# A change to a kernel

A Trainium2 kernel in raw Bass. Each change is traced through the code before it is run; then its result is given, and at the end why.

## The inputs

From the reference program:

~~~python
D_MODEL = 1024
BATCH = 1
SEQ = 1024
DEPTH = 2
N_MIXERS = 3
POOL_WINDOWS = (2, 4, 8, 16)
POOL_GROUPS = len(POOL_WINDOWS)
POOL_GROUP_DIM = D_MODEL // POOL_GROUPS
SGU_CHUNK = 128
SGU_WIDTH = D_MODEL
SGU_HEAD_DIM = 128
SGU_HEADS = SGU_WIDTH // SGU_HEAD_DIM
MLA_HEADS = 16
MLA_Q_LORA = 256
MLA_KV_LORA = 128
MLA_NOPE = 128
MLA_ROPE = 64
MLA_V = 128
ROPE_THETA = 10000.0
Q_BLOCK = 128
D_FF = 4 * D_MODEL
RMS_EPS = 1e-6
LN_EPS = 1e-5
MAX_POS_OFFSET = 4096
N_POOL_LAYERS = len(range(0, DEPTH, N_MIXERS))
N_SGU_LAYERS = len(range(1, DEPTH, N_MIXERS))
N_MLA_LAYERS = len(range(2, DEPTH, N_MIXERS))
DEPTH_2 = 1
GRID_W = 64
HEAD_DIM = 64
D_MIX = D_MODEL
A_HEADS = 8
A_KV_HEADS = 2
B_HEADS = 8
A_WIDTH = A_HEADS * HEAD_DIM
A_KV_WIDTH = A_KV_HEADS * HEAD_DIM
B_WIDTH = B_HEADS * HEAD_DIM
SPLITS = (A_WIDTH, A_KV_WIDTH, A_KV_WIDTH, A_WIDTH, B_WIDTH, B_WIDTH, B_WIDTH, B_WIDTH)
D_IN = sum(SPLITS)
AXIS_DIM = HEAD_DIM // 2
ROPE_PAIRS = AXIS_DIM // 2
def setup_inputs(seed=0):
    out = dict(first_inputs(seed))
    for name, value in second_inputs(seed + 1).items():
        if name != "x":
            out[name + "_2"] = value
    return out
def setup_inputs(seed=0):
    import zlib
    import numpy as np
    out = dict(_drawn_inputs(seed))
    spreads = {}
    factors = {'sgu_ln_g': 4.222,
     'sgu_ln_b': 8.0,
     'sgu_b_s': 2.808,
     'norm_gain_2': 8.0,
     'q_norm_a_2': 8.0,
     'k_norm_a_2': 8.0,
     'na_rpb_2': 35.89,
     'final_norm_gain_2': 7.776}
    for name, (base, spread) in spreads.items():
        noise = np.random.default_rng([zlib.crc32(name.encode()), seed]).standard_normal(out[name].shape)
        drawn = base * np.exp(spread * noise) if base else spread * noise
        out[name] = __import__('jax').numpy.asarray(drawn.astype(out[name].dtype))
    for name, factor in factors.items():
        out[name] = (out[name] * factor).astype(out[name].dtype)
    return out
~~~

## The kernel

This version passes the check below. Parts that the changes do not touch are left out, as marked.

~~~python
import concourse.bass as bass
import numpy as np
from concourse import mybir
F32 = mybir.dt.float32
F32R = mybir.dt.float32r
ALU = mybir.AluOpType
ACT = mybir.ActivationFunctionType
AX_X = mybir.AxisListType.X
P = 128
S = 1024
D = 1024
KT = D // P
NH = 2
H = S // NH
F = 4 * D
UC = 256
UNIT = KT * UC
CHUNKS = F // UC
FT = UC // P
MODS = 6 * KT
STAGES = 4
A_BANKS, D_BANKS = 2, 4
WINDOWS = (2, 4, 8, 16)
HD = 64
QT = S // P
GRID = 64
# ... lines 27 to 62 left out
    def add(self, **more):
        for name, k in more.items():
            self.n[name] += k
# ... lines 66 to 85 left out
def reach(eng, sem, count):
    if not isinstance(count, int) or count > 0:
        eng.wait_ge(sem, count)
def build(nc, x_in, cols_in, const_in, ada_w, pool_w, sgu_in, sgu_ws, sgu_bs, sgu_out, w1, w2,
          rope_in, mask_in, w_in2, rpb, w_out2, out):
    top = [(nc.sbuf_base + 31) // 32 * 32]
    def sb(name, shape, dt=F32, at=None):
        size = 4 * int(np.prod(shape[1:]))
        where = top[0] if at is None else at
        if at is None:
            top[0] += (size + 31) // 32 * 32
        assert where + size <= nc.sbuf_usable_end, name
        return nc.alloc_sbuf_tensor_at(name, shape, dt, offset=where)
    cols = sb("cols", [P, NCOLS])
    const = sb("const", [P, NCONST])
    ones = sb("ones", [P, P])
    epsc = sb("epsc", [P, 3])
    root = sb("root", [P, 1])
    c_act = sb("c_act", [P, KT])
    mod = sb("mod", [P, 2, MODS])
    gain = sb("gain", [P, 5, KT])
    pg = sb("pg", [P, KT])
    std = sb("std", [P, 4])
# ... lines 109 to 113 left out
    X = sb("X", [P, KT, S])
    h_at = top[0]
    Hhi = sb("Hhi", [P, KT, S], F32R)
    Hlo = sb("Hlo", [P, KT, S], F32R)
    m_at = top[0]
    Mhi = sb("Mhi", [P, 2, FT, S], F32R)
    Mlo = sb("Mlo", [P, 2, FT, S], F32R)
    Whi = sb("Whi", [P, 2, UNIT], F32R)
    Wlo = sb("Wlo", [P, 2, UNIT], F32R)
    stage = sb("stage", [P, STAGES, UNIT])
# ... lines 124 to 143 left out
    PW = sb("PW", [P, UNIT], at=acc_at)
    PO = sb("PO", [P, KT, S], at=h_at + 4 * KT * S)
    XSQ = sb("XSQ", [P, 2, S], at=t_at)
    PAD = 16
    PH = sb("PH", [P, 2, PAD + S], at=m_at + 4 * H)
# ... lines 149 to 154 stand in the diff
    KX = nc.dram_tensor("k_heads", (2, 12, HD, S), F32).ap()
    VX = nc.dram_tensor("v_heads", (12, S, 2, HD), F32).ap()
    NF, NI = 14 * GRID, 9 * GRID
    BX = nc.dram_tensor("position_bias", (8, P, NF + NI), F32).ap()
    OH = sb("OH", [P, SLOTS, H], F32R, at=m_at)
    OL = sb("OL", [P, SLOTS, H], F32R, at=m_at + 4 * SLOTS * H)
    TA3 = sb("TA3", [P, 3, H], at=x_at + 20 * S)
    rope = sb("rope", [P, 2, S], at=acc_at)
    QN = sb("QN", [P, 2, H], at=x_at + 8 * S)
# ... lines 164 to 174 left out
    bias = sb("bias", [P, 2, NF + NI], at=m_at + 32 * S)
    mask = sb("mask", [P, NF + NI], at=m_at + 32 * S + 8 * (NF + NI))
    SC = sb("biased", [P, 2, NI], at=t_at + 10 * S)
    PE_ = sb("probs", [P, 2, S], at=t_at)
# ... lines 179 to 187 left out
    PS_ALL = nc.alloc_psum_tensor("banks", [P, 8, H], F32)
    A, Dn, B6, B7 = PS_ALL[:, 0:2, :], PS_ALL[:, 2:6, :], PS_ALL[:, 6, :], PS_ALL[:, 7, :]
    SB_, TP, OB = PS_ALL[:, 0:4, :], PS_ALL[:, 4:6, :], PS_ALL[:, 6:8, :]
    def col(name):
        a, b = COLS[name]
        return cols[:, a:b]
# ... lines 194 to 196 left out
    def half(hf):
        return slice(hf * H, (hf + 1) * H)
    def stats(hf):
        return (B6, A[:, 1, :])[hf]
    def pair_of(hf, v):
        return stats(hf)[:, 0:8].rearrange("p (t v) -> p v t", v=2)[:, v, :]
    def tile(order, i):
        return (i // KT, i % KT) if order == "down" else (i % 4 // 2, 2 * (i // 4) + i % 2)
    def sums(order, hf):
        return SUM if order == "down" or hf == 0 else SUM2
    def adds(order, i):
        return sum(1 <= tile(order, n)[1] < KT - 1 for n in range(i + 1))
    def complete(order, hf):
        return KT * (hf + 1) if order == "down" else 14 + 2 * hf
# ... lines 211 to 218 stand in the diff
    cols_loaded, const_loaded = sem("cols_loaded"), sem("const_loaded")
    x_loaded = [sem(f"x_loaded{k}") for k in range(KT)]
    stage_in = [sem(f"stage_filled{i}") for i in range(STAGES)]
    unit_done = sem("unit_done")
    w_hi = sem("weight_hi")
    a_ready, a_free = sem("a_ready"), sem("a_free")
    d_ready, d_free = sem("d_ready"), sem("d_free")
    tb_ready = sem("tb_ready")
    ta_ready = sem("ta_ready")
    hi_done, lo_done = sem("hi_done"), sem("lo_done")
    sq_done, sum_done, stat_done = sem("square_done"), sem("sum_done"), sem("stat_done")
    g_sq_ready = sem("g_sq_ready")
    std_ready, both_ready, std1_ready = sem("std_ready"), sem("both_ready"), sem("std1_ready")
# ... lines 232 to 237 stand in the diff
    ada_half, ada_sum, mod_done = sem("ada_half"), sem("ada_sum"), sem("mod_done")
    dve_own, c_ready, set_ready = sem("dve_own"), sem("c_ready"), sem("set_ready")
# ... lines 240 to 263 left out
    def src_in(w, c):
        return w.rearrange("(k p) n -> p k n", p=P)[:, :, bass.ds(c * UC, UC)]
    def src_w2(l, c):
        return w2[l].rearrange("(q p) n -> p q n", p=P)[:, bass.ds(c * FT, FT), :]
    def src_ada(l, cc, q):
        return ada_w[l].rearrange("(k p) n -> p k n", p=P)[:, 2 * q:2 * q + 2, bass.ds(cc * D, D)]
# ... lines 270 to 287 left out
    def walk(eng, parts):
        do = {**dict.fromkeys(STEPS, nothing), **parts}
        T = Tally()
        def ada(l, cc, q):
# ... lines 292 to 296 left out
        def split(src, kind=None):
# ... lines 298 to 316 left out
        def norm(which, order="down"):
# ... lines 318 to 320 left out
        A4 = dict(a=4, t=4, h=4)
        D16 = dict(d=16)
        def count_norm(dual=False):
# ... lines 324 to 332 stand in the diff
                step("up", nxt, A4, par, first)
            def down(par, nxt, ahead=4):
                step("down", nxt, D16, mod[:, l, 5 * KT:6 * KT], par, ahead)
            def passes(first, count, with_ada):
# ... lines 337 to 367 left out
        T.add(sp=1)
# ... lines 369 to 386 left out
        T.add(h=2 * KT)
# ... lines 388 to 395 left out
        T.add(sp=1)
        norm(4)
        ahead = [src_in(w_in2, c) for c in range(1, 13)] + [src_in(w_out2, c) for c in range(4)] + [LOADED] * 2
        for T.lead in range(2):
            do["ahead"](T, ahead[T.lead])
        T.lead = 2
# ... lines 402 to 406 left out
        T.add(c=-1)
        do["v_a"](T)
        T.add(a=2)
        do["vals"](T, 0, P, P)
        stores("vals", 0, P, P)
        T.add(c=1, d=8, o=8, ol=8)
# ... lines 413 to 433 left out
        T.add(h=2 * KT)
# ... lines 435 to 438 left out
        T.add(x=2 * KT)
# ... lines 440 to 442 left out
    def load_head(eng, T, kind, i, e, what, ahead=0):
# ... lines 444 to 460 left out
        if what == "q":
            src = QX[:, bass.ds(head, 1), :, :].rearrange("s h p n -> s (h p) n")
        else:
            src = KX["kh kl".split().index(what), bass.ds(kv, 1), :, :].broadcast_to([2, HD, S])
        for s in range(2):
            eng.dma_start(buffer[s * HD:(s + 1) * HD, e, :].bitcast(F32), src[s]).then_inc(qk_loaded[e], 16)
# ... lines 467 to 469 left out
    with block:
        @block.sync
        def _(sync):
            def load(T, src):
                if src is LOADED:
                    return
                s = (T.n["u"] + T.lead) % STAGES
                reach(sync, unit_done, T("u", 1 - STAGES + T.lead))
                sync.dma_start(stage[:, s, :].rearrange("p (a n) -> p a n", a=src.shape[1]),
                               src).then_inc(stage_in[s], 16)
            def start(T):
                sync.dma_start(cols[:], cols_in).then_inc(cols_loaded, 16)
            def opening(T):
                for k in range(KT):
# ... lines 484 to 493 stand in the diff
            def spill(T):
                if T("sp") == 1:
                    sync.wait_ge(x_back_first, 16 * FT)
                    sync.wait_ge(x_back, 16 * (KT - FT))
                for k in range(KT):
                    sync.wait_ge(d_free, T("d", KT + k + 1 - 16))
                    sync.dma_start(x_saved[k * P:(k + 1) * P, :], X[:, k, :]).then_inc(x_stored, 16)
            def spatial(T):
                sync.wait_ge(unit_done, T("u"))
                sync.wait_ge(mod_done, T("mod"))
# ... lines 504 to 506 left out
            def resplit(T):
                sync.wait_ge(x_stored, 16 * KT * T("sp"))
                for k in range(KT):
                    sync.wait_ge(lo_done, T("h", KT + k + 1))
                    sync.dma_start(X[:, k, :], x_saved[k * P:(k + 1) * P, :]).then_inc(x_back_first if k < FT else x_back, 16)
            def store(T, i, n_dma, lo, pairs):
# ... lines 513 to 515 left out
                for dst, src in pairs:
                    sync.dma_start(dst, src).then_inc(slot_stored[(T.n["o"] + i) % SLOTS], 16)
# ... lines 518 to 570 left out
            def position_bias(h):
                for par in range(2):
                    for row, n, at in ((1 - par, 14, 0), (3 - par, 9, NF)):
                        src = bass.AP(rpb.tensor, (h * 15 + row) * 127 + 63, [[127, n], [-1, GRID], [1, GRID]])
# ... lines 575 to 580 left out
            def rotation(T):
                sync.wait_ge(d_free, T("d"))
                sync.wait_ge(mod_done, T("mod"))
                sync.dma_start(rope[:], rope_in.rearrange("c p n -> p c n")).then_inc(rope_loaded, 16)
            def finish(T):
                sync.wait_ge(d_free, T("d"))
                for hf in range(NH):
                    for k in range(KT):
                        reach(sync, x_scaled, T("x", KT * hf + k + 1 - 16))
                        sync.dma_start(out[k * P:(k + 1) * P, half(hf)], X[:, k, half(hf)]).then_inc(out_done, 16)
                sync.wait_ge(out_done, 16 * KT * NH)
# ... lines 592 to 596 left out
        def _(pool):
            def start(T):
                nc.gpsimd.memset(ones[:], 1.0).then_inc(set_ready, 1)
                nc.gpsimd.memset(epsc[:, 0:1], EPS).then_inc(set_ready, 1)
                nc.gpsimd.memset(epsc[:, 1:2], LN_EPS).then_inc(set_ready, 1)
                nc.gpsimd.memset(epsc[:, 2:3], EPS * EPS).then_inc(set_ready, 1)
# ... lines 603 to 622 left out
            def constant_term():
                pool.wait_ge(const_loaded, 16)
# ... lines 625 to 627 left out
                nc.gpsimd.tensor_tensor(window[:], window[:], ones[:, 0:4], ALU.subtract).then_inc(own_window, 1)
                pool.wait_ge(own_window, 6)
                pool.wait_ge(mod_done, 1)
                nc.gpsimd.tensor_tensor(shift[:].rearrange("p (g d) -> p g d", d=2),
                                        mod[:, 0, 0:KT].rearrange("p (g d) -> p g d", d=2),
                                        window[:].rearrange("p (g d) -> p g d", d=1).broadcast_to([P, 4, 2]),
                                        ALU.mult).then_inc(shift_ready, 1)
            def pool_weights_lo():
                pool.wait_ge(pool_w_loaded, 16)
                pool.wait_ge(w_hi, 1)
# ... lines 638 to 646 stand in the diff
                pool.wait_ge(hi_done, n + 1)
                nc.gpsimd.tensor_tensor(Hlo[:, k, :], PG[:, n % 2, :], Hhi[:, k, :].bitcast(F32),
                                        ALU.subtract).then_inc(lo_done, 1)
            def pool_pairs(n):
                k = pooled_tile(n)
                x = PH[:, n % 2]
                pool.wait_ge(tb_ready, 2 * n + 2)
                nc.gpsimd.tensor_tensor(PO[:, k, 1:S], x[:, PAD:PAD + S - 1], x[:, PAD + 1:PAD + S],
# ... lines 655 to 660 stand in the diff
                for n in range(6):
                    pooled_lo(n)
                pool_pairs(6)
# ... lines 664 to 674 left out
            def down(T, gate, par, ahead, then=None):
# ... lines 676 to 696 left out
            def scale(T, u, kind):
                pool.wait_ge(rd_done, T("v", u + 1))
                pool.sem_inc(sums_seen, 1)
                row = PE_[:, u % 2, 0:width(kind, u)]
                nc.gpsimd.tensor_scalar(out=row, in0=row, scalar1=rden[:, u % 4:u % 4 + 1], scalar2=1.0,
                                        op0=ALU.mult, op1=ALU.mult).then_inc(probs_scaled, 1)
            def mask_bias(T, e, part, ahead=0):
# ... lines 704 to 707 left out
                nc.gpsimd.tensor_tensor(bias[:, e, at], bias[:, e, at], mask[:, at], ALU.add).then_inc(bias_masked, 1)
# ... lines 709 to 745 left out
            def attend_end(T):
                pool.wait_ge(mixed_done, T("vg", -3))
                scale(T, -2, "B")
                pool.wait_ge(probs_scaled, T("v", -1))
                gated(T, -3, KT - 1)
                pool.wait_ge(mixed_done, T("vg", -2))
                scale(T, -1, "B")
# ... lines 753 to 759 stand in the diff
        def _(act):
            def start(T):
                act.wait_ge(cols_loaded, 16)
                nc.scalar.activation(c_act[:], col("c"), ACT.Silu).then_inc(c_ready, 1)
            def split(T, src):
                s = T.n["u"] % STAGES
                act.wait_ge(stage_in[s], T.fill() * 16)
                reach(act, a_ready, T("a"))
                reach(act, d_ready, T("d"))
                nc.scalar.activation(Whi[:, T.n["w"] % 2, :], stage[:, s, :], ACT.Copy).then_inc(w_hi, 1)
            def square(T, order, i, dual=False, flip=0):
# ... lines 771 to 774 left out
                elif dual:
                    act.wait_ge(stat_done, T("st", i - 1))
                else:
                    last_hf, last_k = tile(order, i - 2)
                    if last_k == KT - 1:
                        act.wait_ge(stat_done, T("st", 2 * last_hf + 2))
                    else:
                        act.wait_ge(sum_done, T("s", adds(order, i - 1 if last_k == 0 else i - 2)))
                nc.scalar.activation(SQ[:, i % 2, :], X[:, k ^ flip, half(hf)], ACT.Square).then_inc(sq_done, 1)
            def deviation(T, order, hf, dual=False):
                act.wait_ge(set_ready, 6)
                act.wait_ge(stat_done, T("st", complete(order, hf) if dual else 2 * hf + 2))
                reach(act, rstd_own, T("n", hf))
                if dual:
                    nc.scalar.activation(std1[:, hf, :], pair_of(hf, 0), ACT.Sqrt, scale=1.0 / D,
                                         bias=epsc[:, 0:1]).then_inc(std1_ready, 1)
                    act.wait_ge(both_ready, hf + 1)
                source = both[:] if dual else stats(hf)[:, 0:4]
                nc.scalar.activation(std[:], source, ACT.Sqrt, scale=1.0 / D,
                                     bias=epsc[:, 2:3] if dual else epsc[:, 0:1]).then_inc(std_ready, 1)
            def norm_hi(T, which, n):
                hf, k = n // KT, n % KT
                shift = 0.0 if which == 4 else mod[:, which // 2, (which % 2) * 3 * KT + k:(which % 2) * 3 * KT + k + 1]
                act.wait_ge(tb_ready, T("b", n + 1))
                nc.scalar.activation(Hhi[:, k, half(hf)], NB[:, n % 4, :], ACT.Identity, bias=shift).then_inc(hi_done, 1)
            def completed(T, order, i, at, then):
                act.wait_ge(d_free, at)
                square(T, order, i, then == 4, 6 if then == 1 else 0)
                if order == "down":
                    if i == 10:
                        deviation(T, order, 0, then == 4)
                    if i >= 14:
                        norm_hi(T, then, i - 14)
# ... lines 808 to 821 stand in the diff
                reach(act, po_tail, n - 5)
                reach(act, lo_done, n - 1)
                nc.scalar.activation(PG[:, n % 2, :], PO[:, k, :], ACT.Identity, scale=gain[:, 0, k:k + 1],
                                     bias=shift[:, k:k + 1]).then_inc(pooled_g, 1)
                act.wait_ge(pooled_g, n + 1)
                nc.scalar.activation(Hhi[:, k, :], PG[:, n % 2, :], ACT.Copy).then_inc(hi_done, 1)
            def pool(T):
                act.wait_ge(pool_w_loaded, 16)
# ... lines 830 to 843 stand in the diff
                for i in range(4 * j, 4 * j + 4):
                    completed(T, "project", i, i + 1, 1)
# ... lines 846 to 853 left out
            def down(T, gate, par, ahead, then=None):
# ... lines 855 to 864 left out
            def up(T, par, first):
                for hf in range(NH):
                    for f in range(FT):
# ... lines 868 to 872 left out
                        nc.scalar.activation(TB[:, i % 2, :], A[:, i % 2, :], ACT.Relu).then_inc(a_free, 1)
# ... lines 874 to 877 left out
                        nc.scalar.activation(Mhi[:, par, f, half(hf)], TA[:, i % 2, :], ACT.Copy).then_inc(hi_done, 1)
            def values(T, j):
                for i in range(KT):
                    act.wait_ge(a_ready, T("a", i + 1))
                    nc.scalar.activation(V[:, i, j * UC:(j + 1) * UC], A[:, i % 2, 0:UC], ACT.Gelu).then_inc(a_free, 1)
            def gates(T, j):
                for hf in range(NH):
                    for f in range(FT):
# ... lines 886 to 888 left out
                        nc.scalar.activation(X[:, j * FT + f, half(hf)], A[:, i % 2, :], ACT.Gelu).then_inc(a_free, 1)
            def normalise_v(T):
                act.wait_ge(v_norm, 1)
                nc.scalar.activation(vstd[:], mv[:, :, 1], ACT.Sqrt, scale=1.0, bias=epsc[:, 1:2]).then_inc(v_std, 1)
# ... lines 893 to 934 left out
            def head_std(r):
                if r >= 0:
                    act.wait_ge(ss_ready, r + 1)
                    reach(act, hx_own, r - 1)
                    nc.scalar.activation(HR[:, r % 2, :], Dn[:, 0, 0:8], ACT.Sqrt, scale=1.0 / HD,
                                         bias=epsc[:, 0:1]).then_inc(sd_done, 1)
# ... lines 941 to 944 left out
            def plain(T, what, head):
                for i in range(4):
                    slot = slot_for(T, i)
                    act.wait_ge(d_ready, T("d", i + 1))
                    nc.scalar.activation(OH[:, slot, :], Dn[:, i, :], ACT.Copy,
                                         scale=HD ** -0.5 if what == "q" else 1.0).then_inc(out_hi, 1)
# ... lines 951 to 959 left out
            def silu(T, j):
                for i in range(4):
# ... lines 962 to 964 left out
                    nc.scalar.activation(X[:, j * FT + f, half(hf)], A[:, i % 2, :], ACT.Silu).then_inc(a_free, 1)
# ... lines 966 to 973 left out
            def probs_hi(T, u, kind):
                for g, first, m in banks(width(kind, u)):
# ... lines 976 to 978 left out
                    nc.scalar.activation(probs_t(PTh, u, kind, first, m), TP[:, g, 0:m * P]
                                         .rearrange("p (k q) -> p k q", q=P), ACT.Copy).then_inc(th_done, 1)
            def lower_half(T, g):
                act.wait_ge(o_ready, T("vg", g + 1))
                reach(act, os_done, T("vg", g - 1))
                nc.scalar.activation(OT[0:HD, g % 2, :], OB[HD:P, g % 2, :], ACT.Copy).then_inc(ot_done, 1)
# ... lines 985 to 1005 left out
        def _(dve):
# ... lines 1007 to 1012 left out
                dve.wait_ge(c_ready, 1)
            def ada(T, l, cc, q):
# ... lines 1015 to 1021 stand in the diff
                    nc.vector.tensor_scalar(out=acc[:], in0=stage[:, s, 0:D], scalar1=c_act[:, 0:1], scalar2=None,
                                            op0=ALU.mult).then_inc(ada_half, 1)
                else:
                    nc.vector.scalar_tensor_tensor(out=acc[:], in0=stage[:, s, 0:D], scalar=c_act[:, 2 * q:2 * q + 1],
                                                   in1=acc[:], op0=ALU.mult, op1=ALU.add).then_inc(ada_half, 1)
                dve.wait_ge(ada_half, T("ada", 1))
                nc.vector.scalar_tensor_tensor(out=acc[:], in0=stage[:, s, D:2 * D],
# ... lines 1029 to 1037 stand in the diff
                if first == 0:
                    dve.wait_ge(w_hi, T("w", 1 + w - T.n["w"]))
                at = slice(first * UNIT // 2, after * UNIT // 2)
                ins = nc.vector.tensor_tensor(Wlo[:, w % 2, at], stage[:, u % STAGES, at],
                                              Whi[:, w % 2, at].bitcast(F32), ALU.subtract)
                if after == 2:
                    ins.then_inc(unit_done, 1)
            def make_gain(T, which):
                if which == 4:
# ... lines 1047 to 1050 left out
                    nc.vector.tensor_tensor(gain[:, 4, :], col("final_g"), col("gain2"), ALU.mult).then_inc(gain_ready, 1)
                    return
                l, sc = which // 2, (which % 2) * 3 * KT + KT
                dve.wait_ge(mod_done, T("mod"))
# ... lines 1055 to 1057 left out
            def invert(T, hf, dual=False):
                if dual:
                    dve.wait_ge(stat_done, T("st", complete("down", hf)))
                    reach(dve, std_ready, T("n", hf))
                    dve.wait_ge(std1_ready, hf + 1)
                    nc.vector.tensor_scalar(out=both[:], in0=pair_of(hf, 0), scalar1=EPS, scalar2=None,
                                            op0=ALU.mult).then_inc(dve_own, 1)
                    own[0] += 1
                    dve.wait_ge(dve_own, own[0])
                    nc.vector.tensor_tensor(both[:], both[:], pair_of(hf, 1), ALU.add) \
                        .then_inc(both_ready, 1)
                dve.wait_ge(std_ready, T("n", hf + 1))
                reach(dve, rstd_ready, T("n", hf))
# ... lines 1071 to 1085 stand in the diff
                group, last, reach_back = k // 2, PH[:, n % 2, :], 1
                dve.wait_ge(set_ready, 6)
                dve.wait_ge(tb_ready, 2 * n + 2)
# ... lines 1089 to 1093 left out
                                                       scalar=1.0 / WINDOWS[group], in1=PH[:, n % 2, PAD:],
                                                       op0=ALU.mult, op1=ALU.subtract))
                chained(nc.vector.tensor_tensor(PF[:], last[:, PAD:PAD + 16],
# ... lines 1097 to 1132 stand in the diff
                    dve.wait_ge(d_ready, i + 1)
                    nc.vector.scalar_tensor_tensor(out=X[:, k, half(hf)], in0=Dn[:, i % D_BANKS, :],
                                                   scalar=pg[:, k:k + 1], in1=X[:, k, half(hf)],
# ... lines 1136 to 1140 left out
            def norm_scaled(T, which, n):
                hf, k = n // KT, n % KT
                if k == 0:
                    dve.wait_ge(rstd_ready, T("n", hf + 1))
                dve.wait_ge(gain_ready, T("g", 1))
                reach(dve, lo_done, T("h", n - 3))
                nc.vector.scalar_tensor_tensor(out=NB[:, n % 4, :], in0=X[:, k, half(hf)],
                                               scalar=gain[:, which, k:k + 1], in1=(B7, Dn[:, 0, :])[hf],
                                               op0=ALU.mult, op1=ALU.mult).then_inc(tb_ready, 1)
# ... lines 1150 to 1195 left out
            def down(T, gate, par, ahead, then=None):
                add_to_x(T, gate, then, split_at=(4, 6))
            def spatial(T):
                dve.wait_ge(ws_loaded, 32)
                dve.wait_ge(row_sum, 1)
                for h in range(KT):
                    bank = (B6, B7)[h // 4]
# ... lines 1203 to 1228 left out
            def mix(T, j):
                for h in range(2):
                    head = 2 * j + h
                    for hf in range(NH):
# ... lines 1233 to 1236 left out
                        bank = Dn[:, i % D_BANKS, :]
# ... lines 1238 to 1338 left out
            def row_maxima(T, u, kind, n):
# ... lines 1340 to 1343 left out
                else:
                    first, rows = neighbourhood(u % QT)
# ... lines 1346 to 1351 left out
                    bank = SB_[:, 2 * (u % 2):2 * (u % 2) + 2, :].rearrange("p b n -> p (b n)")[:, 0:n]
# ... lines 1353 to 1400 left out
            def scale_x(T):
                invert(T, 0)
                for hf in range(NH):
                    dve.wait_ge(rstd_ready, T("n", hf + 1))
# ... lines 1405 to 1410 left out
            walk(dve, dict(start=start, prepare=prepare, ada=ada, mods=mods, weights_lo=weights_lo,
                           opening=opening, norm=norm, pool=pool, up=up, down=down, spatial=spatial,
# ... lines 1413 to 1415 left out
        def _(pe):
# ... lines 1417 to 1421 left out
            def weights(T, at):
                c = T.n["c"] % 2
                return Whi[:, c, at:at + P], Wlo[:, c, at:at + P]
            def start(T):
                pe.wait_ge(set_ready, 6)
            def ada(T, l, cc, q):
                pass
# ... lines 1429 to 1435 stand in the diff
                ins.then_inc(ada_sum, 1)
            def stat(T, hf, squares, start, stop, weights=None):
                rhs = ones[:, 0:1] if weights is None else weights
                n = rhs.shape[-1]
                for t in range(4):
                    ins = nc.tensor.matmul(stats(hf)[:, n * t:n * t + n], squares[:, t * P:(t + 1) * P], rhs,
                                           start=start and t == 0, stop=stop and t == 3)
                ins.then_inc(stat_done, 1)
# ... lines 1444 to 1451 left out
                hf, k = tile("down", i)
# ... lines 1453 to 1455 left out
            def spread(T, hf, bank):
                pe.wait_ge(rstd_own, T("n", hf + 1))
                if T.n["n"] == 0:
                    pe.wait_ge(const_loaded, 16)
                along_columns(bank).then_inc(rstd_ready, 1)
# ... lines 1461 to 1465 left out
            def completed(T, i, then):
                if i == 2:
                    reach(pe, mod_done, T("mod"))
                    reach(pe, std_ready, T("n"))
                if then == 4 and i >= 2:
                    both_stats(T, i - 2)
                elif i == 9:
                    first_seven(T, "down", 0)
                elif i == 10:
                    eighth(T, "down", 0)
# ... lines 1476 to 1505 stand in the diff
                    both_stats(T, 15)
                else:
                    first_seven(T, order, 1)
                    eighth(T, order, 1)
                if order == "project":
                    pe.wait_ge(tb_ready, T("b"))
                    spread(T, 0, B7)
                spread(T, 1, Dn[:, 0, :])
            def pool_group(T, j):
                g = 3 - j
                for i in range(4):
                    hf, d, n = i // 2, i % 2, 4 * j + i
                    reach(pe, d_free, n - D_BANKS + 1)
                    for kk in range(2):
                        pe.wait_ge(lo_done, 2 * j + kk + 1)
                        ins = product(Dn[:, i, :], weights(T, (2 * g + kk) * 2 * P + d * P),
                                      (Hhi[:, 2 * g + kk, half(hf)], Hlo[:, 2 * g + kk, half(hf)]),
# ... lines 1523 to 1548 stand in the diff
                    for f in range(FT):
                        i = hf * FT + f
                        reach(pe, a_free, T("a", i - A_BANKS + 1))
                        for k in range(KT):
                            if first and f == 0:
                                pe.wait_ge(lo_done, T("h", hf * KT + k + 1 - 2 * KT))
                            ins = product(A[:, i % A_BANKS, :], weights(T, k * UC + f * P),
                                          (Hhi[:, k, half(hf)], Hlo[:, k, half(hf)]), k == 0, k == KT - 1)
                        ins.then_inc(a_ready, 1)
            def down(T, gate, par, ahead, then=None):
                pe.wait_ge(unit_done, T("uc"))
# ... lines 1560 to 1571 left out
            def spatial(T):
                pe.wait_ge(ws_masked, KT)
                pe.wait_ge(tb_ready, T("b"))
# ... lines 1575 to 1577 left out
            def values(T, j):
                pe.wait_ge(unit_done, T("uc"))
# ... lines 1580 to 1684 left out
            def vals(T, head, at, n):
                pe.wait_ge(unit_done, T("uc"))
                c = T.n["c"] % 2
                for i in range(QT):
# ... lines 1689 to 1696 left out
                    tok, bank = slice(i * P, (i + 1) * P), Dn[:, i % D_BANKS, 0:n]
# ... lines 1698 to 1703 left out
            def scores(T, u, kind, n, before):
# ... lines 1705 to 1712 left out
                for at in range(0, n, H):
                    m = min(H, n - at)
                    bank = SB_[:, 2 * (u % 2) + at // H, 0:m]
# ... lines 1716 to 1780 left out
def rope_tables():
    t = np.arange(S)
    inv = np.float32(10000.0) ** (-np.arange(16, dtype=np.float32) * np.float32(2.0 / 32))
    row = (t // GRID).astype(np.float32)[:, None] * inv
# ... lines 1785 to 1830 left out
~~~

## The check

Each version is built for the chip and then run in the instruction-level simulator with its race detector on. The run must end, and the outputs must be finite and agree with the reference within bounds. A version can fail by a data race, a semaphore race, a deadlock, NaN or inf, wrong values, a read of memory that it has not written, or a refusal by the build. The simulator fills memory that was never written with NaN and refuses most reads of bytes that still belong to an earlier tile.

## Change 1, to the kernel above

~~~diff
--- before.py
+++ after.py
@@ -149,6 +149,12 @@
     PS = sb("PS", [P, 2, PAD + S], at=m_at + 4 * H + 8 * (PAD + S))
     PG = sb("PG", [P, 2, S], at=m_at + 4 * H + 16 * (PAD + S))
     PF = sb("PF", [P, 16], at=m_at + 4 * H + 24 * (PAD + S) )
+    RS = sb("RS", [P, 2, H], at=m_at + 27200)
+    C3 = sb("C3", [P, KT, D], at=h_at)
+    w_at = m_at + 32 * S
+    rows = sb("rows", [1, 2, D], at=w_at + 4 * UNIT)
+    acc3 = sb("acc3", [P, D], at=w_at + 12 * UNIT)
+    row2 = sb("row2", [1, 1, D], at=w_at + 12 * UNIT + 4 * D)
     window = sb("window", [P, 4])
     shift = sb("shift", [P, KT])
     QX = nc.dram_tensor("q_heads", (2, 16, HD, S), F32).ap()
@@ -211,8 +217,9 @@
     def pooled_tile(n):
         return KT - 2 - n // 2 * 2 + n % 2
     def pool_columns(cc):
-        return {0: A[:, 0, 0:KT], 1: A[:, 0, KT:2 * KT], 2: A[:, 1, 0:KT], 3: A[:, 0, 2 * KT:3 * KT],
-                4: A[:, 0, 4 * KT:5 * KT]}[cc]
+        return A[:, cc == 2, cc * KT:cc * KT + KT]
+    def row_bank(cc, h):
+        return PS_ALL[0:1, (2 + 2 * cc if cc < 2 else 6) + h, :]
     def half_of(r):
         return r % 4 // 2 if r < 8 else r - 8
     sem = nc.alloc_semaphore
@@ -232,6 +239,9 @@
     x_rescaled = sem("x_rescaled")
     r1_own, r1_ready = sem("r1_own"), sem("r1_ready")
     rstd_own, rstd_ready = sem("rstd_own"), sem("rstd_ready")
+    x_sum, x_std, x_rstd = sem("x_sum"), sem("x_std"), sem("x_rstd")
+    row_ready, row_copied = sem("row_ready"), sem("row_copied")
+    c3_loaded, c3_scaled, c3_added = sem("c3_loaded"), sem("c3_scaled"), sem("c3_added")
     own_window, shift_ready = sem("own_window"), sem("shift_ready")
     pooled_g, po_tail = sem("pooled_scaled"), sem("pooled_tail")
     pool_w_loaded, pool_w_split = sem("pool_w_loaded"), sem("pool_w_split")
@@ -324,9 +334,9 @@
             T.add(q=2 * KT, s=0 if dual else 12, st=2 * KT if dual else 4, n=2)
         do["start"](T)
         do["opening"](T)
-        T.add(q=KT, st=2 * KT, n=2)
+        T.add(q=KT)
         do["pool"](T)
-        T.add(u=21, ada=4, mod=4, w=2, c=1, b=16, h=KT, g=1, d=16)
+        T.add(u=17, ada=4, mod=3, w=2, c=1, b=16, h=KT, g=1, d=16)
         T.n["un"] = T.n["u"]
         def mlp(l, ada_passes):
             def up(par, nxt, first=False):
@@ -484,10 +494,13 @@
                     sync.dma_start(X[:, k, :], x_in[k * P:(k + 1) * P, :]).then_inc(x_loaded[k], 16)
                 sync.dma_start(const[:], const_in).then_inc(const_loaded, 16)
             def pool(T):
-                for u in range(21):
+                for u in range(17):
+                    if u == 4:
+                        for q in range(4):
+                            sync.dma_start(C3[:, 2 * q:2 * q + 2, :], src_ada(0, 3, q)).then_inc(c3_loaded, 16)
                     if u == 8:
                         sync.dma_start(PW[:].rearrange("p (a n) -> p a n", a=KT), src_pool).then_inc(pool_w_loaded, 16)
-                    src = src_in(w1[0], 0) if u == 16 else src_ada(0, (u - u // 17) // 4, (u - u // 17) % 4)
+                    src = src_in(w1[0], 0) if u == 12 else src_ada(0, u // 4 if u < 12 else 4, (u - u // 13) % 4)
                     reach(sync, unit_done, u + 1 - STAGES)
                     sync.dma_start(stage[:, u % STAGES, :].rearrange("p (a n) -> p a n", a=src.shape[1]),
                                    src).then_inc(stage_in[u % STAGES], 16)
@@ -638,9 +651,9 @@
                 nc.gpsimd.tensor_tensor(Wlo[:, 0, :], PW[:], Whi[:, 0, :].bitcast(F32),
                                         ALU.subtract).then_inc(pool_w_split, 1)
             def first_weights_lo():
-                pool.wait_ge(unit_done, 16)
+                pool.wait_ge(unit_done, 12)
                 pool.wait_ge(w_hi, 2)
-                nc.gpsimd.tensor_tensor(Wlo[:, 1, :], stage[:, 16 % STAGES, :], Whi[:, 1, :].bitcast(F32),
+                nc.gpsimd.tensor_tensor(Wlo[:, 1, :], stage[:, 12 % STAGES, :], Whi[:, 1, :].bitcast(F32),
                                         ALU.subtract).then_inc(unit_done, 1)
             def pooled_lo(n):
                 k = pooled_tile(n)
@@ -655,6 +668,12 @@
                                         ALU.subtract).then_inc(po_tail, 1)
                 nc.gpsimd.tensor_tensor(PO[:, k, 0:1], x[:, PAD:PAD + 1], x[:, PAD:PAD + 1],
                                         ALU.subtract).then_inc(po_ready, 1)
+            def opening(T):
+                for k in range(1, KT):
+                    pool.wait_ge(c3_scaled, k + 1)
+                    reach(pool, c3_added, k - 1)
+                    nc.gpsimd.tensor_tensor(acc3[:], C3[:, 0, :] if k == 1 else acc3[:], C3[:, k, :],
+                                            ALU.add).then_inc(c3_added, 1)
             def pool_step(T):
                 constant_term()
                 pool_weights_lo()
@@ -753,7 +772,7 @@
                 pool.wait_ge(probs_scaled, T("v"))
                 gated(T, -2, KT - 1)
                 gated(T, -1, KT - 1)
-            walk(pool, dict(start=start, pool=pool_step, down=down,
+            walk(pool, dict(start=start, opening=opening, pool=pool_step, down=down,
                             spatial=spatial, project=project, heads=heads, attend=attend,
                             attend_end=attend_end))
         @block.scalar
@@ -808,14 +827,25 @@
             def opening(T):
                 for k in range(KT):
                     act.wait_ge(x_loaded[k], 16)
-                    reach(act, stat_done, 2 * k - 2)
+                    reach(act, x_sum, 2 * k - 2)
                     nc.scalar.activation(XSQ[:, k % 2, :], X[:, k, :], ACT.Square).then_inc(sq_done, 1)
                 act.wait_ge(set_ready, 6)
                 for hf in range(NH):
-                    act.wait_ge(stat_done, 2 * KT - 1 + hf)
-                    reach(act, rstd_own, hf)
-                    nc.scalar.activation(std[:], stats(hf)[:, 0:4], ACT.Sqrt, scale=1.0 / D,
-                                         bias=epsc[:, 0:1]).then_inc(std_ready, 1)
+                    act.wait_ge(x_sum, 2 * KT - 1 + hf)
+                    nc.scalar.activation(RS[:, hf, :], (B7, B6)[hf], ACT.Sqrt, scale=1.0 / D,
+                                         bias=epsc[:, 0:1]).then_inc(x_std, 1)
+                act.wait_ge(c3_loaded, 16 * 4)
+                for k in range(KT):
+                    nc.scalar.activation(C3[:, k, :], C3[:, k, :], ACT.Copy,
+                                         scale=c_act[:, k:k + 1]).then_inc(c3_scaled, 1)
+                copy_row(0)
+                copy_row(1)
+            def copy_row(cc):
+                act.wait_ge(row_ready, cc + 1)
+                act.wait_ge(unit_done, 4 * cc + 4)
+                for h in range(2):
+                    nc.scalar.activation((rows[0:1, cc, half(h)] if cc < 2 else row2[0:1, 0, half(h)]),
+                                         row_bank(cc, h), ACT.Copy).then_inc(row_copied, 1)
             def scaled(n):
                 k = pooled_tile(n)
                 act.wait_ge(po_ready, n + 1)
@@ -830,14 +860,18 @@
                 nc.scalar.activation(Whi[:, 0, :], PW[:], ACT.Copy).then_inc(w_hi, 1)
                 act.wait_ge(gain_ready, 1)
                 act.wait_ge(shift_ready, 1)
+                act.wait_ge(c3_added, KT - 1)
                 for n in range(6):
+                    if n == 1:
+                        copy_row(2)
                     scaled(n)
                 squares_of(T, 0)
                 scaled(6)
                 squares_of(T, 1)
                 scaled(7)
-                act.wait_ge(stage_in[16 % STAGES], 16 * (16 // STAGES + 1))
-                nc.scalar.activation(Whi[:, 1, :], stage[:, 16 % STAGES, :], ACT.Copy).then_inc(w_hi, 1)
+                act.wait_ge(stage_in[12 % STAGES], 16 * (12 // STAGES + 1))
+                act.wait_ge(mod_done, 2)
+                nc.scalar.activation(Whi[:, 1, :], stage[:, 12 % STAGES, :], ACT.Copy).then_inc(w_hi, 1)
                 squares_of(T, 2)
                 squares_of(T, 3)
             def squares_of(T, j):
@@ -1015,7 +1049,7 @@
                 s = T.n["u"] % STAGES
                 if q == 0:
                     dve.wait_ge(pool_w_split, 1)
-                    reach(dve, ada_sum, T("mod", -3))
+                    reach(dve, ada_sum, T("mod"))
                 dve.wait_ge(stage_in[s], T.fill() * 16)
                 reach(dve, unit_done, T("u"))
                 if q == 0:
@@ -1029,9 +1063,9 @@
                                                scalar=c_act[:, 2 * q + 1:2 * q + 2], in1=acc[:], op0=ALU.mult,
                                                op1=ALU.add).then_inc(unit_done, 1)
             def mods(T, l, cc):
-                dve.wait_ge(ada_sum, T("mod", -2))
+                dve.wait_ge(ada_sum, T("mod", 1))
                 b = COLS[f"ada_b{l}"][0]
-                sums_of = pool_columns(4) if T.n["mod"] == 3 else B6[:, 0:KT]
+                sums_of = pool_columns(4) if T.n["mod"] == 2 else B6[:, 0:KT]
                 nc.vector.tensor_tensor(mod[:, l, bass.ds(cc * KT, KT)], sums_of,
                                         cols[:, bass.ds(cc * KT + b, KT)], ALU.add).then_inc(mod_done, 1)
             def weights_lo(T, u, w, first, after):
@@ -1071,15 +1105,16 @@
                 nc.vector.reciprocal(rstd[:], std[:]).then_inc(rstd_own, 1)
             def opening(T):
                 for hf in range(NH):
-                    invert(T, hf)
+                    dve.wait_ge(x_std, hf + 1)
+                    nc.vector.reciprocal(RS[:, hf, :], RS[:, hf, :]).then_inc(x_rstd, 1)
             def normed(n):
                 k = pooled_tile(n)
-                for hf, bank in enumerate((B7, B6)):
-                    dve.wait_ge(rstd_ready, hf + 1)
+                for hf in range(NH):
+                    dve.wait_ge(x_rstd, hf + 1)
                     if n >= 2:
                         reach(dve, po_ready, n - 1)
                     nc.vector.scalar_tensor_tensor(out=PH[:, n % 2, PAD + hf * H:PAD + (hf + 1) * H],
-                                                   in0=X[:, k, half(hf)], scalar=0.5 if k < 2 else 1.0, in1=bank,
+                                                   in0=X[:, k, half(hf)], scalar=0.5 if k < 2 else 1.0, in1=RS[:, hf, :],
                                                    op0=ALU.mult, op1=ALU.mult).then_inc(tb_ready, 1)
             def pooled(n):
                 k = pooled_tile(n)
@@ -1097,36 +1132,36 @@
                                                 con("invc")[:, group * 16:(group + 1) * 16], ALU.mult))
                 nc.vector.tensor_tensor(PO[:, k, 0:16], PF[:], PH[:, n % 2, PAD:PAD + 16],
                                         ALU.subtract).then_inc(po_ready, 1)
-            def first_mods(cc, n, units):
-                dve.wait_ge(unit_done, units)
-                at = slice(cc * KT, (cc + n) * KT)
-                sums_of = A[:, 0, 0:2 * KT] if n == 2 else pool_columns(cc)
-                nc.vector.tensor_tensor(mod[:, 0, at], sums_of, col("ada_b0")[:, at], ALU.add).then_inc(mod_done, 1)
+            def first_mods(count, *columns):
+                dve.wait_ge(ada_sum, count)
+                for cc in columns:
+                    at = slice(cc * KT, (cc + 1) * KT)
+                    ins = nc.vector.tensor_tensor(mod[:, 0, at], pool_columns(cc), col("ada_b0")[:, at], ALU.add)
+                ins.then_inc(mod_done, 1)
             def pool(T):
                 for n in range(6):
                     normed(n)
                     pooled(n)
                     if n == 2:
-                        first_mods(0, 2, 8)
+                        first_mods(1, 0, 1, 3)
                         T.add(mod=1)
                         make_gain(T, 0)
                         T.add(mod=-1)
                 normed(6)
                 normed(7)
-                first_mods(2, 1, 12)
+                first_mods(2, 2)
                 dve.wait_ge(mod_done, 2)
                 chained(nc.vector.tensor_tensor(pg[:], mod[:, 0, 2 * KT:3 * KT], col("pool_scale"), ALU.mult))
                 for j in range(3):
                     add_pooled(j)
-                first_mods(3, 1, 16)
-                T.add(u=17, mod=3)
+                T.add(u=13, mod=2)
                 for q in range(4):
                     ada(T, 0, 4, q)
                     T.add(u=1, ada=1)
                     if q == 1:
                         add_pooled(3)
                 mods(T, 0, 4)
-                T.add(u=-21, ada=-4, mod=-3)
+                T.add(u=-17, ada=-4, mod=-2)
             def add_pooled(j):
                 for i in range(4 * j, 4 * j + 4):
                     hf, k = i % 4 // 2, KT - 2 - 2 * j + i % 2
@@ -1429,7 +1464,7 @@
             def mods(T, l, cc):
                 pe.wait_ge(unit_done, T("u"))
                 reach(pe, mod_done, T("mod"))
-                sums_of = pool_columns(4) if T.n["mod"] == 3 else B6[:, 0:KT]
+                sums_of = pool_columns(4) if T.n["mod"] == 2 else B6[:, 0:KT]
                 for j in range(KT):
                     ins = nc.tensor.matmul(sums_of[:, j:j + 1], acc[:, j * P:(j + 1) * P], ones[:, 0:1],
                                            start=True, stop=True)
@@ -1476,30 +1511,43 @@
                 if i == 12:
                     reach(pe, tb_ready, T("b"))
                     spread(T, 0, B7)
-            def ada_columns(u):
+            def ada_rows(u):
                 cc, q = u // 4, u % 4
                 if u == 0:
                     pe.wait_ge(c_ready, 1)
                 if u == 8:
-                    pe.wait_ge(std_ready, 2)
-                if u == 12:
-                    pe.wait_ge(mod_done, 1)
+                    pe.wait_ge(x_std, 2)
                 pe.wait_ge(stage_in[u % STAGES], 16 * (u // STAGES + 1))
                 for k in range(2):
-                    for j in range(KT):
-                        at = k * D + j * P
-                        ins = nc.tensor.matmul(pool_columns(cc)[:, j:j + 1], stage[:, u % STAGES, at:at + P],
-                                               c_act[:, 2 * q + k:2 * q + k + 1],
-                                               start=q == k == j == 0, stop=q == 3 and k == 1 and j == KT - 1)
+                    for h in range(2):
+                        ins = nc.tensor.matmul(row_bank(cc, h), c_act[:, 2 * q + k:2 * q + k + 1],
+                                               stage[:, u % STAGES, k * D + h * H:k * D + (h + 1) * H],
+                                               start=q + k == 0, stop=q + k == 4)
+                        if q == 3 and k == 1 and h == 0:
+                            ins.then_inc(row_ready, 1)
                 ins.then_inc(unit_done, 1)
+            def turn_rows(cc):
+                pe.wait_ge(row_copied, 2 * cc + 2)
+                row = rows[0:1, cc] if cc < 2 else row2[0:1, 0]
+                for j in range(KT):
+                    ins = nc.tensor.matmul(pool_columns(cc)[:, j:j + 1], row[:, j * P:(j + 1) * P], ones[0:1, 0:1],
+                                           start=True, stop=True)
+                return ins
             def opening(T):
                 for k in range(KT):
                     pe.wait_ge(sq_done, k + 1)
                     for hf in range(NH):
-                        stat(T, hf, XSQ[:, k % 2, half(hf)], k == 0, k == KT - 1)
-                ada_columns(0)
-                spread(T, 0, B7)
-                spread(T, 1, B6)
+                        nc.tensor.matmul((B7, B6)[hf], ones[:], XSQ[:, k % 2, half(hf)], start=k == 0,
+                                         stop=k == KT - 1).then_inc(x_sum, 1)
+                for u in range(9):
+                    ada_rows(u)
+                turn_rows(0)
+                turn_rows(1)
+                pe.wait_ge(c3_added, KT - 1)
+                for j in range(KT):
+                    ins = nc.tensor.matmul(pool_columns(3)[:, j:j + 1], acc3[:, j * P:(j + 1) * P], ones[:, 0:1],
+                                           start=True, stop=True)
+                ins.then_inc(ada_sum, 1)
             def norm(T, which, order):
                 if which == 4:
                     both_stats(T, 14)
@@ -1523,26 +1571,23 @@
                                       kk == 0, kk == 1)
                     ins.then_inc(d_ready, 1)
                     if n == 14:
-                        pe.wait_ge(tb_ready, 2 * KT)
+                        pe.wait_ge(mod_done, 2)
                         first_seven(T, "project", 0)
                     if n == 15:
                         eighth(T, "project", 0)
             def pool(T):
-                for u in range(1, 10):
-                    ada_columns(u)
+                ada_rows(9)
                 pe.wait_ge(pool_w_split, 1)
+                pe.wait_ge(row_copied, 4)
                 pool_group(T, 0)
-                for u in range(10, 13):
-                    ada_columns(u)
-                pool_group(T, 1)
-                for u in range(13, 15):
-                    ada_columns(u)
-                pool_group(T, 2)
-                ada_columns(15)
-                pool_group(T, 3)
-                T.add(u=21, mod=3)
+                ada_rows(10)
+                ada_rows(11)
+                turn_rows(2).then_inc(ada_sum, 1)
+                for j in range(1, 4):
+                    pool_group(T, j)
+                T.add(u=17, mod=2)
                 mods(T, 0, 4)
-                T.add(u=-21, mod=-3)
+                T.add(u=-17, mod=-2)
             def up(T, par, first=False):
                 pe.wait_ge(unit_done, T("uc"))
                 for hf in range(NH):
~~~

### Trace

1. Diff, hunk by hunk.
 - Buffers: RS at m_at+27200; C3 over Hhi (h_at); rows over Whi[1]; acc3 and row2 over Wlo[1].
 - pool_columns: A bank 0 (cc 0, 1, 3, 4) and bank 1 (cc 2). row_bank: banks 2-3, 4-5, 6-7 for cc 0, 1, 2.
 - Nine semaphores are new: x_sum, x_std, x_rstd, row_ready, row_copied, c3_*.
 - walk: st and n leave the opening; u goes 21→17 and mod 4→3.
 - sync: 17 units, plus four C3 DMAs at u==4.
 - Pool: first_weights_lo uses unit 12; the new opening sums C3 into acc3.
 - ACT: x_sum/x_std, C3 scaling and copy_row; copy_row(2) sits inside the scaled loop.
 - DVE: reciprocal into RS; normed reads RS; first_mods and counts change.
 - PE: ada_rows, turn_rows, the new opening; pool is reordered.

2. Space and aliases. UNIT = 8*256 = 2048, so each Whi or Wlo slot has 8192 bytes. Mhi plus Mlo is 32768 = 32*S bytes, so w_at is Whi's start. rows is at w_at+8192 (Whi[1]) and takes 8192 bytes. acc3 fills the first 4096 bytes of Wlo[1], and row2 the second 4096. C3 is 8*1024*4 = 32768 bytes, exactly Hhi.
 RS ends at m_at+27200+4096 = m_at+31296, below 32768. PF starts at m_at+2048+24*1040 = m_at+27008 and ends at 27072, below RS. No overlap here.

3. Opening sums. PE writes `(B7, B6)[hf]` with `start=k == 0`, one bank per half, and increments x_sum twice per k. ACT's XSQ reuse waits `2 * k - 2`: k=2 waits 2 (both halves of k=0), k=7 waits 12. The reads wait 15 and 16, the final matmuls of hf 0 and hf 1. Each rhs is 512 fp32 columns, one bank, as the Trainium skill's PSUM page requires. DVE inverts RS after x_std and reads it after x_rstd. This closes.

4. Rows. ada_rows uses `start=q + k == 0, stop=q + k == 4`: true only at q=k=0 and at q=3,k=1, for each h's own bank. row_ready rises at u=3, 7, 11, so to 1, 2, 3. unit_done rises once per u. copy_row(cc) waits row_ready cc+1 and unit_done 4cc+4: (1,4), (2,8), (3,12). u=8 is the first row write of banks 6 and 7, and it waits x_std 2, after ACT's reads of B7 and B6. Clean.

5. Can the opening finish? sync loads u=0..3 without a positive wait, then issues C3 before u=4's wait, so c3_loaded reaches 64. Units 4..8 wait unit_done 1..5, supplied by PE. ACT scales C3 eight times, Pool adds seven times, and c3_added reaches 7. ACT then copies rows 0 and 1 with unit_done 8, which PE reaches at u=7. PE turns them after row_copied 2 and 4, does the acc3 matmuls, and increments ada_sum to 1. The opening completes.

6. Reuse of aliases. ACT waits c3_added 7 before scaled writes Hhi over C3. Whi[1] is written after `act.wait_ge(mod_done, 2)`; mod_done 2 follows ada_sum 2, which follows turn_rows(2), hence all reads of rows, row2 and acc3. Wlo[1] is written after w_hi 2. Ordered.

7. Counts after the pool step. DVE enters ada with T.u=13; Pool supplies the 13th unit_done. mods waits ada_sum T("mod", 1)=3 with mod=2, and PE supplies the third. The stage of unit 12 is slot 0, fourth fill, 64. These agree.

8. DVE's const read. The old normed waited rstd_ready, and PE's spread waits const_loaded when n is 0, so that wait also covered `con("invc")` in pooled. The new normed waits only x_rstd and, from n = 2 on, po_ready. sync issues const after the X loads, and nothing printed on this new path waits const_loaded for DVE. Lines 1089 to 1093 are left out, so a direct wait there cannot be excluded. A possible race stays open.

9. The pool step, PE against ACT. PE's order is:
 `ada_rows(9)`, `pe.wait_ge(pool_w_split, 1)`, `pe.wait_ge(row_copied, 4)`, `pool_group(T, 0)`, `ada_rows(10)`, `ada_rows(11)`, `turn_rows(2)`.
 ACT's order is:
 `for n in range(6): if n == 1: copy_row(2)` and then `scaled(n)`.
 Does pool_group(0) need anything ACT does after copy_row(2)?
 For j=0, i=0 it waits `pe.wait_ge(lo_done, 2 * j + kk + 1)`: lo_done 1 at kk=0, lo_done 2 at kk=1.
 lo_done comes from Pool's pooled_lo(n), which waits `hi_done, n + 1`; the second increment needs hi_done 2. hi_done comes from ACT's scaled: scaled(0) gives 1, scaled(1) gives 2.

10. Values at the stop. ACT finishes scaled(0): hi_done 1. Pool's pooled_lo(0): lo_done 1. ACT enters copy_row(2) and waits row_ready 3; the value is 2, from u=3 and u=7. The third comes only from ada_rows(11). unit_done is 10 (u=0..9) against the 12 required.
 PE has issued ada_rows(9) and stands in pool_group(0), i=0, kk=1, waiting lo_done 2. Pool stands in pooled_lo(1), waiting hi_done 2. ACT cannot reach scaled(1) until copy_row(2) ends.
 Is there another source for any of these? At this point in the walk hi_done and lo_done have no other producer: their other printed increments belong to later norms and up steps. row_ready appears only in ada_rows. No engine breaks the circle, whatever the timing.

11. Correction check: might the waits be met before ACT arrives? ada_rows(10) and (11) follow pool_group(0) in PE's own program, and PE waits in program order. PE's reordering in the Trainium skill's TensorE page moves only LDWEIGHTS ahead, never a matmul past a blocked wait. So the cycle holds.

12. Remaining places. DVE goes on with its normed/pooled loop and first_mods(1, ...), then blocks at first_mods(2, 2), whose ada_sum 2 comes from turn_rows(2). sync stops at u=14, which waits unit_done 11. Statistics banks: first_seven at n=14 writes B6 after copy_row(2) in order, so nothing further arises there.

13. Weighing. The cycle ACT copy_row(2) → PE ada_rows(11) → PE pool_group(0) → Pool pooled_lo(1) → ACT scaled(1) → ACT copy_row(2) is met on every schedule. The const read is a possible race that depends on unprinted lines; if real, it could be reported before the stop. The forecast is a deadlock in the first pool step.

Verdict before the run: it deadlocks (chance of passing: 3 in 100).

### Result

The version failed with a data race.

~~~text
RaceCondition: Single-core race (core 0)
READ(const_50) without proper synchronization with prior op WRITE(const_50) that updates const_loaded to 16, but this READ only waited on const_loaded >= 0. The prior op is SDMA packets on HWDGE queue of SP (qSPDynamicHW) engines 0,1,2,3,4,5,6,7,8,9,10,11,12,13,14,15 (#9 on engine 0).
Prior Instruction I-143 :  SP DMACopy out=[dt.float32@const_50_set:[[576, 128], [1, 576]]] in=[dt.float32@const_set:[[576, 128], [1, 576]]] queue=qSPDynamicHW mode=Copy oob_is_err=True cce_op=AluOpType.bypass single_packet=False ant_dge_precooked=True  update:S[const_loaded]+=16
Current Instruction I-4711 : DVE TensorTensor wait:S[dve_own]>=5 out=[dt.float32@PF_95_set:[[16, 128], [1, 16]]] in=[dt.float32@PS_93_set+1056:[[2080, 128], [1, 16]], dt.float32@const_50_set+560:[[576, 128], [1, 16]]] op=AluOpType.mult  update:S[dve_own]++1
~~~

## Trying a fix

Step 8 found it: I-4711, DVE's product into PF_95, reads const_50 unordered after I-143, SP's load. DVE must wait for const_loaded 16; its opening does so once for every read. Steps 9 and 10's deadlock remains behind it: copy_row(2) must follow scaled(1).

~~~diff
--- before.py
+++ after.py
@@ -863,5 +863,5 @@
                 act.wait_ge(c3_added, KT - 1)
                 for n in range(6):
-                    if n == 1:
+                    if n == 2:
                         copy_row(2)
                     scaled(n)
@@ -1108,4 +1108,5 @@
                     dve.wait_ge(x_std, hf + 1)
                     nc.vector.reciprocal(RS[:, hf, :], RS[:, hf, :]).then_inc(x_rstd, 1)
+                dve.wait_ge(const_loaded, 16)
             def normed(n):
                 k = pooled_tile(n)
~~~

DVE now waits for the only const load, which depends on none of its later work. With scaled(1) ahead of copy_row(2), hi_done and lo_done reach 2, pool_group(0) ends, and ada_rows(11) raises row_ready to 3 and unit_done to 12. No count or buffer changes. The remaining risk is a second fault further on, in left-out lines or in the reused banks and buffers, which this run never reached. Chance of passing: 84 in 100.

The patched version passed the check.

The run confirms that the two hunks together pass the check, which is no run on a chip. The patch cures the fault, but no run tested either hunk alone. The wait in `opening` also holds DVE's `normed(0)` and the first sums in `pooled` behind the const load, as `rstd_ready` did before the change; a wait just before the PF product would do for the printed read.

## Why change 1 failed

The deciding rule is the message's and also the Trainium skill's: its DMA page says that only the full completion count shows that the data has landed, so here DVE's read needs an order after that count.

Before the change `normed` waited `rstd_ready`. PE raised that in `spread`, whose `if T.n["n"] == 0:` branch waits `const_loaded` for 16, so DVE inherited the order through PE. The change drops the opening's two `spread` calls, and `x_rstd`, raised by DVE after ACT's `x_std`, carries no such order.

A chip could therefore read stale constants. The load is issued right after the X loads, but no wait orders the read after its completion (not run).

For the cycle the rule is that each engine takes its waits in program order: what an earlier wait on PE needs may not stand behind an ACT wait that a later PE instruction feeds.

The trace in hindsight. Step 8 found the pair: "The new normed waits only x_rstd", with `spread`'s wait on `const_loaded` gone. It left the race open, and step 13 then forecast the stop because its cycle is "met on every schedule".

That ranking was the error. Step 13 itself noted that the race could be reported before the stop. The printed order shows why it was: `pooled` for n = 0 follows `opening` on DVE with no dependence on ACT's `copy_row(2)`, so a certain stop did not outrank an unordered read on a path that it does not block. Step 1 also miscounts: the diff adds eight semaphores, not nine (three `x_*`, two `row_*`, three `c3_*`); nothing later rests on it.

The cycle of steps 9 to 11 recounts correctly, but the first run stopped before showing it, and no run had the const wait without the move of `copy_row(2)`.

To carry over. When a change replaces a wait on another engine's semaphore, list what that engine had itself waited for, here `const_loaded` inside `spread`, and check that each later reader still comes after it, by its own wait, by an earlier wait on its engine or through another chain. Rank two faults by which the program reaches first, not by which is the surer stop.
